# Two transformer layers with convolution, paged latent attention and Winograd-style feed-forwards

A Trainium2 kernel in raw Bass, and a series of changes to it. Each change is traced through the code, then its result is given.

SyncE loads inputs and streams weight units through a four-slot ring, while GpSimd gathers value rows. TensorE writes numbered tiles into PSUM: `slot_of` gives each tile a pair of banks, and the tile's last matmul adds one to `psum_full`; the Trainium skill's page "TensorE: Matmul & The Clock Gate" states that matmuls start and complete in program order. DVE waits for a tile with `full(t)`, reads it and adds one to `psum_free`, and TensorE's `free(t)` waits on that count before a slot is written again. ScalarE applies gains and computes squares, square roots and activation functions, with counting semaphores between it and DVE. DVE reads the norm tile `T_N0` first, because the column tiles are scaled by the `rstd` that comes from it.

## The inputs

The reference program's inputs, by name, type and shape:

~~~text
x_prompt: float32 [1, 512, 1024]
x_sample: float32 [8, 4, 1024]
cache_ckv: float32 [1, 160, 128, 256]
cache_kpe: float32 [1, 160, 128, 32]
state_conv: float32 [1, 8, 2, 512]
page_table: int32 [8, 16]
p_prompt: float32 [2, 1, 512, 256]
p_sample: float32 [2, 8, 4, 256]
norm_mix: float32 [2, 1024]
w_in_ab: float32 [1, 1024, 2208]
conv_w: float32 [1, 3, 512]
q_norm: float32 [1, 384]
w_uq: float32 [1, 384, 768]
kv_norm: float32 [1, 256]
w_uk: float32 [1, 256, 8, 64]
w_uv: float32 [1, 256, 8, 64]
w_out_ab: float32 [1, 1024, 1024]
w_in_c: float32 [1, 1024, 2048]
v_norm: float32 [1, 1024]
w_s: float32 [1, 8, 128, 128]
b_s: float32 [1, 8, 128]
w_out_c: float32 [1, 1024, 1024]
norm_ffn: float32 [2, 1024]
w_ff1: float32 [2, 1024, 4096]
w_ff2: float32 [2, 4096, 1024]
norm_ple: float32 [2, 1024]
w_ple_gate: float32 [2, 1024, 1024]
w_ple: float32 [2, 256, 1024]
norm_f: float32 [1024]
~~~

## The kernel

This version passes the check below. Parts that the changes do not touch are left out, as marked.

~~~python
from contextlib import ExitStack
import numpy as np
import concourse.bass as bass
from concourse import mybir
P = 128
D = 1024
KD = D // P
TP, NB, TD = 512, 8, 4
TS = NB * TD
T = TP + TS
TH = T // 2
CW, H, NOPE, ROPE, VD, R, QR = 512, 8, 64, 32, 64, 256, 384
PAGE, NPG, POOL, PAST = 128, 16, 160, 2048
DFF, PLE = 4096, 256
EPS = 1e-6
SCALE = float(NOPE + ROPE) ** -0.5
UNIT = 2048
SLOTS = 4
U_INAB, N_INAB = 0, 9
U_OUTAB = U_INAB + N_INAB
U_FFN = [U_OUTAB + 4, 0]
U_PLE = [U_FFN[0] + 32, 0]
U_INC = U_PLE[0] + 5
U_OUTC = U_INC + 8
U_FFN[1] = U_OUTC + 4
U_PLE[1] = U_FFN[1] + 32
N_UNITS = U_PLE[1] + 5
T_N0 = 2
T_COL = [0, 1, 3, 4, 5, 6, 7, 10, 11, 21, 22, 23, 24, 25, 26, 27, 28, 29]
T_NQ, T_NKV = 8, 9
T_UQ = 12
T_QL = T_UQ + 8
T_UK = 30
T_UV = T_UK + 4
T_OUTAB = T_UV + 4
T_N1 = T_OUTAB + 8
T_PP = [T_N1 + 1, 0]
T_NP = [T_PP[0] + 8, 0]
T_GATE = [T_NP[0] + 1, 0]
T_N3 = T_GATE[0] + 8
T_INC = T_N3 + 1
T_NV = T_INC + 16
T_SP = T_NV + 1
T_OUTC = T_SP + 16
# ... lines 45 to 48 left out
T_NF = T_GATE[1] + 8
H_OUTAB = 0
H_FFN = [8, 0]
H_GATE = [16, 0]
H_OUTC = 24
H_FFN[1] = 32
H_GATE[1] = 40
NPR = H * 4
ORDER = P1, P3, P2, P6, P5, P7, P4 = range(7)
READ = [P2, P6, P3, P7, P5, P4]
GROUPS = 32
BANKS = 6
def done(g, product):
    return 7 * g + product + 1
def slot_of(t):
    if t < T_OUTAB:
        return 2 if t == T_N0 else (0, 1, 3)[(t - (t > T_N0)) % 3]
    for l in (1, 0):
        if t >= T_PP[l] - 1:
            return (t - (T_PP[l] - 1) + 3) % 4 if t == T_PP[l] - 1 else (t - T_PP[l] + 3) % 4
    return (t - T_OUTAB) % 4
def tiles_through(u):
    for first, tile, per in ((U_PLE[1] + 1, T_GATE[1], 2), (U_PLE[1], T_PP[1], 8),
                             (U_OUTC, T_OUTC, 2), (U_INC, T_INC, 2), (U_PLE[0] + 1, T_GATE[0], 2),
                             (U_PLE[0], T_PP[0], 8), (U_OUTAB, T_OUTAB, 2)):
        if u >= first:
            return tile + per * (u - first + 1)
    return T_COL[2 * u + 1] + 1
def build(nc, a):
    F = mybir.dt.float32
    ACT = mybir.ActivationFunctionType
    ALU = mybir.AluOpType
    AX = mybir.AxisListType.X
    ctx = ExitStack()
    with ctx:
        def sb(name, shape, dt=F):
            return ctx.enter_context(nc.sbuf_tensor(name, shape, dt))
        def sem(name):
            return ctx.enter_context(nc.semaphore(name))
        h = sb("h", [P, KD, T])
        A = sb("A", [P, KD, T])
        B = sb("B", [P, KD, T])
        XIN, HID = (A, B), (B, A)
# ... lines 92 to 99 left out
        S = arena[:, 16192:26432]
# ... lines 101 to 107 left out
        psum = ctx.enter_context(nc.psum_tensor("psum", [P, 8, 512], F))
# ... lines 109 to 116 left out
        Q = arena[:, 0:4352].rearrange("p (h t) -> p h t", h=H)
# ... lines 118 to 123 left out
        PW = PAST + 32
# ... lines 125 to 143 left out
        K = A_flat[:, 0:4096].rearrange("p (h n) -> p h n", h=H)
# ... lines 145 to 149 left out
        UPS = TP + 2
        ups = lambda c, o, n: up[:, c % 2, UPS:UPS + 48].rearrange("p (b t) -> p b t", b=NB)[:, :, o:o + n]
        tok = lambda x: x.rearrange("p (b t) -> p b t", b=NB)
        rope = B
        stat = lambda g, i, n=1: small[:, 32 + 24 * g + i:32 + 24 * g + i + n]
        Pp = rbuf
# ... lines 156 to 159 left out
        pemb = S[:, 8448 + 512:8448 + 512 + 2 * T].rearrange("p (k t) -> p k t", k=2)
        quarter = lambda u, i, j: ring[:, u % SLOTS, :].rearrange("p (c j i m) -> p c j i m", c=4, j=2, i=2)[:, :, j, i, :]
        wsum = lambda g, n: S[:, 2048 * (g % 2):2048 * (g % 2) + 2048].rearrange("p (n c m) -> p n c m", n=4, c=4)[:, n - 1]
        work = lambda n: S[:, 4096 + TH * n:4096 + TH * n + TH]
        p1_of, c11_of, c12_of = (lambda g: work(g % 2)), (lambda g: work(2 + g % 2)), (lambda g: work(4 + g % 2))
        u2, u3, u4, c2 = work(6), work(7), work(8), work(9)
        stage_f = stage[:, :, :].rearrange("p c t -> p (c t)")
        XT = stage_f[:, 0:16 * TH].rearrange("p (n c t) -> p n c t", n=4, c=4)
        HT = stage_f[:, 16 * TH:32 * TH].rearrange("p (n c t) -> p n c t", n=4, c=4)
        bank = lambda g, n: psum[:, (7 * g + n) % BANKS, 0:TH]
        N1, N2 = slice(0, TH), slice(TH, T)
        slot = lambda t: psum[:, 2 * slot_of(t):2 * slot_of(t) + 2, :]
        halves = lambda x: x.rearrange("p (a t) -> p a t", a=2)
        pv = lambda t: slot(t)[:, :, 0:TH]
        w_loaded = [sem(f"w_loaded{i}") for i in range(SLOTS)]
        x_loaded = [sem(f"x_loaded{i}") for i in range(4)]
        gains_loaded = sem("gains_loaded")
        c_loaded = sem("c_loaded")
        attw_loaded = sem("attw_loaded")
        spw_loaded = sem("spw_loaded")
        pemb_loaded = sem("pemb_loaded")
        ids_loaded = sem("ids_loaded")
        vidx_loaded = sem("vidx_loaded")
        k_loaded = [sem(f"k_loaded{i}") for i in range(4)]
        v_loaded = [sem(f"v_loaded{i}") for i in range(2)]
        vidx_step = sem("vidx_step")
        consts = sem("consts")
        psum_full = sem("psum_full")
        psum_free = sem("psum_free")
        x_ready = sem("x_ready")
        sq_ready = sem("sq_ready")
        sum_step = sem("sum_step")
        var_ready = sem("var_ready")
        root_done = sem("root_done")
# ... lines 194 to 226 left out
        xt_ready = sem("xt_ready")
        ht_ready = sem("ht_ready")
        p1_read = sem("p1_read")
        dve_read = sem("dve_read")
        c11_ready = sem("c11_ready")
        c12_ready = sem("c12_ready")
        relu_done = sem("relu_done")
        hid11_ready = sem("hid11_ready")
        hid12_ready = sem("hid12_ready")
        hid2_ready = sem("hid2_ready")
        scale_ready = sem("scale_ready")
        stored = sem("stored")
        block = ctx.enter_context(nc.Block())
        @block.sync
        def _(sp):
            def unit(u):
                for l in range(2):
                    if U_FFN[l] <= u - SLOTS < U_PLE[l]:
                        sp.wait_ge(prod, done(GROUPS * l + u - SLOTS - U_FFN[l], P4))
                        break
                else:
                    if u >= SLOTS:
                        sp.wait_ge(psum_full, tiles_through(u - SLOTS))
                sp.dma_start(ring[:, u % SLOTS, :], a["weights"][u]).then_inc(w_loaded[u % SLOTS], 16)
            sp.dma_start(gains[:], a["gains"]).then_inc(gains_loaded, 16)
            xT = a["xT"].rearrange("(k p) t -> p k t", p=P)
            for i in range(4):
                sp.dma_start(h[:, 2 * i:2 * i + 2, :], xT[:, 2 * i:2 * i + 2, :]).then_inc(x_loaded[i], 16)
                if i == 0:
                    unit(0)
            unit(1)
            sp.dma_start(ident[:], a["ident"]).then_inc(c_loaded, 16)
            sp.dma_start(masks[:], a["masks"]).then_inc(c_loaded, 16)
            unit(2)
            sp.dma_start(rope[:, 4:6, :], a["rope"]).then_inc(c_loaded, 16)
            sp.dma_start(stt.rearrange("p c b t -> p (c b t)"), a["state"]).then_inc(c_loaded, 16)
            unit(3)
            sp.dma_start(arena[:, 4352:10496], a["attw"]).then_inc(attw_loaded, 16)
            sp.dma_start(vidx[:], a["vidx"]).then_inc(vidx_loaded, 16)
            sp.dma_start(pt[:], a["page_table"]).then_inc(ids_loaded, 16)
            sp.wait_ge(ids_loaded, 16)
            def keys(s):
                if s >= 4:
                    sp.wait_ge(k_scored, s // 2 - 1)
                _, pages = nc.values_load_multi_w_load_instructions(pt[0:1, 4 * s:4 * s + 4], engines=[sp.engine],
                                                                    min_val=0, max_val=POOL - 1)
                for bb in range(4):
                    sp.dma_start(kring[:, s % 4, bb, :, :].rearrange("p c n -> p (c n)"),
                                 a["keys"][bass.ds(pages[bb], 1), :, :].rearrange("o p n -> (o p) n"))\
                      .then_inc(k_loaded[s % 4], 16)
            for s in range(4):
                keys(s)
            for u in range(4, 9):
                unit(u)
            for s in range(4, 20):
                keys(s)
            for u in range(U_OUTAB, U_OUTAB + 4):
                unit(u)
            sp.wait_ge(dve_x, 4)
            sp.dma_start(a["ckvT"].rearrange("(k p) t -> p k t", p=P), ckv).then_inc(stored, 16)
            sp.wait_ge(conv_done, 1)
            sp.dma_start(a["kpeT"], ssum[64:96, :]).then_inc(stored, 16)
            sp.dma_start(a["convp"].rearrange("p c t -> p (c t)"), ctails[:, 0:8]).then_inc(stored, 16)
            sp.dma_start(a["convs"].rearrange("p c b t -> p (c b t)"), ctails[:, 8:72]).then_inc(stored, 16)
# ... lines 291 to 315 left out
        def _(pool):
            pool.memset(ones[:], 1.0).then_inc(consts, 1)
            pool.memset(up[:, :, 0:2], 0.0).then_inc(consts, 1)
            pool.wait_ge(vidx_loaded, 16)
            pool.tensor_scalar(vidx[:, 0, :], vidx[:, 0, :], 64, None, ALU.mult).then_inc(vidx_step, 1)
            pool.wait_ge(vidx_step, 1)
            pool.tensor_tensor(vidx[:, 0, :], vidx[:, 0, :], vidx[:, 1, :], ALU.add).then_inc(vidx_step, 1)
            pool.wait_ge(vidx_step, 2)
            rows = a["rows"].rearrange("o (i t) r -> (o i) (t r)", t=2)
            pool.wait_ge(psum_full, T_QL + 1)
            for s in range(16):
                if s >= 2:
                    pool.wait_ge(v_used, s - 1)
                for bb in range(4):
                    pool.indirect_dma_start(
                        vring[:, s % 2, bb, :], None, rows,
                        bass.IndirectOffsetOnAxis(ap=vidx[:, 0, 4 * s + bb:4 * s + bb + 1], axis=0))\
                        .then_inc(v_loaded[s % 2], 16)
        @block.tensor
        def _(pe):
            def free(t):
                if t >= 4:
                    pe.wait_ge(psum_free, t - 3 if t >= T_OUTAB else t - 2)
            def ones_tile(t, chunks):
                free(t)
                for n, c in enumerate(chunks):
                    for i in range(2):
                        last = pe.matmul(slot(t)[:, i, 0:TH], ones[:], c[:, TH * i:TH * i + TH],
                                         start=n == 0, stop=n == len(chunks) - 1)
                last.then_inc(psum_full, 1)
            def tile(t, lhs, x, ks, x_sem=None, x_base=0, q=None, q_tiles=0, q_x=0):
                if q is None:
                    free(t)
                else:
                    pe.wait_ge(psum_free, q * q_tiles + (t - 3))
                for k in range(ks):
                    if x_sem is not None:
                        pe.wait_ge(x_sem, x_base + k + 1 if q is None or not q_x else q * q_x + (x_base + k + 1))
                    for i in range(2):
                        w = lhs(k)
                        last = pe.matmul(slot(t)[0:w.shape[-1], i, 0:TH], w, x[:, k, TH * i:TH * i + TH],
                                         start=k == 0, stop=k == ks - 1)
                last.then_inc(psum_full, 1)
                return last
            def unit_tiles(u, t, n, x, x_sem, x_base, q=None, q_x=0):
                if q is None:
                    pe.wait_ge(w_loaded[u % SLOTS], 16 * (u // SLOTS + 1))
                else:
                    pe.wait_ge(w_loaded[u % SLOTS], q * 32 + 16 * (u // SLOTS + 1))
                w = ring[:, u % SLOTS, :].rearrange("p (k m) -> p k m", k=KD)
                for j in range(n):
                    tile(t + j, lambda k: w[:, k, j * P:(j + 1) * P], x, KD, x_sem, x_base, q, 16, q_x)
            def product(g, n, lhs, x, x_sem, x_at):
                if 7 * g + n >= BANKS:
                    gb, nb = divmod(7 * g + n - BANKS, 7)
                    if nb == P1:
                        pe.wait_ge(p1_read, gb + 1)
                    else:
                        pe.wait_ge(dve_read, 6 * gb + READ.index(nb) + 1)
                for c in range(4):
                    if x_sem is not None:
                        pe.wait_ge(x_sem, x_at(c))
                    end = pe.matmul(bank(g, n), lhs[:, c, :], x(c), start=c == 0, stop=c == 3)
                end.then_inc(prod, 1)
            def group(g, u, X, XS, x1, x2, x2_at, xs, xs_at):
                pe.wait_ge(w_loaded[u % SLOTS], 16 * (u // SLOTS + 1))
                product(g, P1, quarter(u, 0, 0), lambda c: X[:, 2 * c, N1], *x1)
                pe.wait_ge(wsum_ready, g + 1)
                product(g, P3, wsum(g, 4), lambda c: X[:, 2 * c + 1, N2], x2, lambda c: x2_at(c, 0))
                product(g, P2, quarter(u, 0, 1), lambda c: X[:, 2 * c + 1, N1], x2, lambda c: x2_at(c, 1))
                product(g, P6, wsum(g, 2), lambda c: XS[:, 1, c, :], xs, xs_at)
                product(g, P5, wsum(g, 1), lambda c: XS[:, 0, c, :], None, None)
                product(g, P7, wsum(g, 3), lambda c: XS[:, 2, c, :], None, None)
                product(g, P4, quarter(u, 1, 1), lambda c: XS[:, 3, c, :], None, None)
            def ffn(l):
                pe.wait_ge(psum_free, T_PP[l] - 1)
                for q in range(4):
                    for j in range(4):
# ... lines 394 to 396 left out
                        if q == 0 and j == 0:
                            pe.wait_ge(sum_step, 8 * (2 + 3 * l))
                            ones_tile(T_PP[l] - 1, [ssum[:, :]])
                    for j in range(4):
# ... lines 401 to 404 left out
            def banks_read(g, n):
                pe.wait_ge(p1_read, g + 1)
                pe.wait_ge(dve_read, 6 * g + n + 1)
            def ple(l):
                u = U_PLE[l]
                pe.wait_ge(pemb_loaded, 16 * (l + 1))
                pe.wait_ge(w_loaded[u % SLOTS], 16 * (u // SLOTS + 1))
                w = ring[:, u % SLOTS, :].rearrange("p (k m) -> p k m", k=2)
                for m in range(8):
                    if m == 1:
                        banks_read(GROUPS * (l + 1) - 1, READ.index(P4))
                    tile(T_PP[l] + m, lambda k: w[:, k, m * P:(m + 1) * P], pemb, 2)
                pe.wait_ge(sum_step, 8 * (3 + 3 * l))
                ones_tile(T_NP[l], [ssum[:, :]])
                for j in range(4):
                    unit_tiles(u + 1 + j, T_GATE[l] + 2 * j, 2, XIN[l], x_ready, 8 * (2 + 3 * l))
            def in_ab(n):
                u = n // 2
                if n % 2 == 0:
                    pe.wait_ge(w_loaded[u % SLOTS], 16 * (u // SLOTS + 1))
                w = ring[:, u % SLOTS, :].rearrange("p (k m) -> p k m", k=KD)
                tile(T_COL[n], lambda k: w[:, k, (n % 2) * P:(n % 2 + 1) * P], A, KD, x_ready, 0)
            in_ab(0)
            in_ab(1)
            pe.wait_ge(consts, 2)
            pe.wait_ge(sum_step, 8)
            ones_tile(T_N0, [ssum[:, :]])
            for n in range(2, 7):
                in_ab(n)
            pe.wait_ge(act_x, 5)
            ones_tile(T_NQ, [qsq[:, i, :] for i in range(3)])
            ones_tile(T_NKV, [qsq[:, i, :] for i in range(3, 5)])
            in_ab(7)
            in_ab(8)
            pe.wait_ge(attw_loaded, 16)
            pe.wait_ge(dve_x, 3)
            for m in range(8):
                tile(T_UQ + m, lambda k: wuq[:, k, m * P:(m + 1) * P], cq, 3)
            pe.wait_ge(qs_ready, 1)
            free(T_QL)
            qlat = slot(T_QL).rearrange("p a (c r) -> p a c r", c=4)
            for hd in range(H):
                rows = slice(64 * (hd % 2), 64 * (hd % 2) + 64)
                for c in range(3):
                    n = 96 if c < 2 else 64
                    pe.matmul(qlat[0:n, hd % 2, c, hd // 2 * 32:hd // 2 * 32 + 32], wukT[rows, hd // 2, 96 * c:96 * c + n],
                              qs[rows, hd // 2, :], start=True, stop=True)
            for c in range(2):
                last = pe.transpose(qlat[0:32, c, 3, :], ckv[:, c, TP:T], ident[:])
            last.then_inc(psum_full, 1)
            def score_pair(m):
# ... lines 456 to 467 left out
            def score_new(g):
                pe.wait_ge(sc_copied, 4 * g + 4)
                for c in range(3):
                    last = pe.matmul(psum[:, 4, 0:32], qx[:, c, P * g:P * g + P], knew[:, c, :],
                                     start=c == 0, stop=c == 2)
                last.then_inc(new_full, 1)
            def turn(g, n):
                m = 5 * g + n
                pe.wait_ge(s_exp, m + 1)
                if n >= 2:
                    pe.wait_ge(st_ready, m - 1)
                if n < 4:
                    for j in range(4):
                        first = 512 * n + 256 * (j // 2) + j % 2
                        last = pe.transpose(psum[:, 4 + n % 2, j * P:(j + 1) * P], Ps[:, first:first + 255:2], ident[:])
                else:
                    last = pe.transpose(psum[0:32, 4, 0:P], Ps[:, PAST:PW], ident[:])
                last.then_inc(st_full, 1)
            def values_pair(g, r):
                s = 8 * g + r
                pe.wait_ge(v_loaded[s % 2], 64 * (s // 2 + 1))
                if r == 0:
                    pe.wait_ge(st_ready, 5 * g + 5)
                for t in range(2):
                    for bb in range(4):
                        last = pe.matmul(psum[32 * bb:32 * bb + 32, 5, 0:R], PTs[:, 2 * r + t, 32 * bb:32 * bb + 32],
                                         vring[:, s % 2, bb, R * t:R * t + R], start=r == 0 and t == 0, stop=False)
                last.then_inc(v_used, 1)
            def values_new(g):
                for bb in range(4):
                    last = pe.matmul(psum[32 * bb:32 * bb + 32, 5, 0:R], PTs[0:32, 16, 32 * bb:32 * bb + 32],
                                     ckv_tok, start=False, stop=True)
                last.then_inc(o_full, 1)
            def turn_out(g):
                pe.wait_ge(oT_ready, g + 1)
                for c in range(2):
                    last = pe.transpose(psum[:, 5, c * P:(c + 1) * P], oT[:, c * P:(c + 1) * P], ident[:])
                last.then_inc(ot_full, 1)
# ... lines 506 to 529 left out
            def paged(n):
# ... lines 531 to 548 left out
                elif n == 33:
                    turn_out(1)
            pe.wait_ge(psum_free, T_OUTAB)
            for n in range(NPR + 2):
                if n < NPR:
# ... lines 554 to 591 left out
            ple(0)
            pe.wait_ge(sum_step, 32)
            ones_tile(T_N3, [ssum[:, :]])
            for j in range(8):
# ... lines 596 to 599 left out
            for g in range(8):
                t = T_SP + 2 * g
                free(t)
                for i in range(4):
                    pe.transpose(slot(t)[:, 0, i * P:(i + 1) * P], v[:, g, i * P:(i + 1) * P], ident[:])
                pe.transpose(slot(t)[0:32, 1, 0:P], v[:, g, TP:T], ident[:]).then_inc(psum_full, 1)
                t += 1
                pe.wait_ge(psum_free, t)
                for i in range(4):
                    pe.matmul(slot(t)[:, 0, i * P:(i + 1) * P], vtk[:, i, g * P:(g + 1) * P], wsM[:, g, :],
                              start=True, stop=True)
                pe.matmul(slot(t)[:, 1, 0:32], vts[:, g * P:(g + 1) * P], wsSM[:, g, :],
                          start=True, stop=True).then_inc(psum_full, 1)
            pe.wait_ge(psum_free, T_OUTC)
            for j in range(4):
                unit_tiles(U_OUTC + j, T_OUTC + 2 * j, 2, HID[1], None, 0)
            ffn(1)
            ple(1)
            pe.wait_ge(sum_step, 56)
            ones_tile(T_NF, [ssum[:, :]])
        @block.scalar
        def _(act):
            def norm_chunk(n, h_base, X, m):
                if h_base is not None:
                    act.wait_ge(h_done, h_base + m + 1)
                act.activation(X[:, m, :], h[:, m, :], ACT.Copy, scale=gain(n, m)).then_inc(x_ready, 1)
                if 8 * n + m >= 2:
                    act.wait_ge(sum_step, 8 * n + m - 1)
                act.activation(sq[:, m % 2, :], h[:, m, :], ACT.Square).then_inc(sq_ready, 1)
            def norm_in(n, h_base, last_reader, X):
                if last_reader:
                    act.wait_ge(psum_full, last_reader)
                for m in range(KD):
                    norm_chunk(n, h_base, X, m)
            def root(n, x):
                act.wait_ge(var_ready, n + 1)
                act.activation(x, x, ACT.Sqrt).then_inc(root_done, 1)
            def copy_p1(g):
                act.wait_ge(prod, done(g, P1))
                if g >= 2:
                    act.wait_ge(dve_read, 6 * (g - 2) + READ.index(P6) + 1)
                act.activation(p1_of(g), bank(g, P1), ACT.Copy).then_inc(p1_read, 1)
            def up_group(l, g, f, j):
                act.wait_ge(c11_ready, f + 1)
                act.activation(c11_of(f), c11_of(f), ACT.Relu).then_inc(relu_done, 1)
                act.wait_ge(relu_done, 2 * f + 1)
                act.activation(HID[l][:, 2 * j, N1], c11_of(f), ACT.Square).then_inc(hid11_ready, 1)
                act.wait_ge(c12_ready, f + 1)
                act.activation(c12_of(f), c12_of(f), ACT.Relu).then_inc(relu_done, 1)
                act.wait_ge(relu_done, 2 * f + 2)
                act.activation(HID[l][:, 2 * j, N2], c12_of(f), ACT.Square).then_inc(hid12_ready, 1)
            def hidden(l):
                for q in range(4):
                    for j in range(4):
                        copy_p1(GROUPS * l + 8 * q + j)
                        up_group(l, GROUPS * l + 8 * q + j, 16 * l + 4 * q + j, j)
                    for j in range(4):
                        copy_p1(GROUPS * l + 8 * q + 4 + j)
                        if q == 3 and j:
                            norm_chunk(2 + 3 * l, H_FFN[l], XIN[l], 2 * j - 2)
                            norm_chunk(2 + 3 * l, H_FFN[l], XIN[l], 2 * j - 1)
                norm_chunk(2 + 3 * l, H_FFN[l], XIN[l], 6)
                norm_chunk(2 + 3 * l, H_FFN[l], XIN[l], 7)
            def gates(l):
                for m in range(9):
                    if m < 8:
                        act.wait_ge(psum_free, T_GATE[l] + m + 1)
                        act.activation(rbuf[:, m % 2, :], rbuf[:, m % 2, :], ACT.Sigmoid).then_inc(act_x, 1)
                    if m:
                        norm_chunk(3 + 3 * l, H_GATE[l], HID[l], m - 1)
            act.wait_ge(gains_loaded, 16)
            for m in range(8):
                if m % 2 == 0:
                    act.wait_ge(x_loaded[m // 2], 16)
                act.activation(A[:, m, :], h[:, m, :], ACT.Copy, scale=gain(0, m)).then_inc(x_ready, 1)
            for m in range(8):
                if m >= 2:
                    act.wait_ge(sum_step, m - 1)
                act.activation(sq[:, m % 2, :], h[:, m, :], ACT.Square).then_inc(sq_ready, 1)
            root(0, rstd[:])
            for i in range(5):
                act.wait_ge(psum_free, max(T_COL[i] + 1, i + 2))
                act.activation(qsq[:, i, :], cq[:, i, :] if i < 3 else ckv[:, i - 3, :], ACT.Square).then_inc(act_x, 1)
            root(1, sq[:, 0, :])
            root(2, sq[:, 1, :])
            def raw(g, r):
                act.wait_ge(k_scored, 2 * (4 * g + r) + 2)
                if g:
                    act.wait_ge(st_full, 5)
                act.activation(Ps[:, 512 * r:512 * r + 512], psum[:, 4, :], ACT.Copy).then_inc(sc_copied, 1)
            def soft(g, n):
                act.wait_ge(s_max, g + 1)
                piece = Ps[:, 512 * n:512 * n + 512] if n < 4 else Ps[:, PAST:PW]
                act.activation(piece, piece, ACT.Exp, bias=stat(g, 8), scale=SCALE if n < 4 else 1.0,
                               accum_out=stat(g, 11 + n)).then_inc(s_exp, 1)
            def out_scaled(g):
                act.wait_ge(o_full, g + 1)
                act.wait_ge(s_inv, g + 1)
                if g:
                    act.wait_ge(ot_full, 1)
                act.activation(oT, psum[:, 5, 0:R], ACT.Copy, scale=stat(g, 10)).then_inc(oT_ready, 1)
            def paged(n):
                if n < 16 and n % 4 == 3:
                    raw(1, n // 4)
                elif n == 16:
                    out_scaled(0)
                elif 17 <= n < 22:
                    soft(1, n - 17)
                elif n == 32:
                    out_scaled(1)
# ... lines 710 to 736 left out
            for m in range(16):
                act.wait_ge(psum_free, T_INC + m + 1)
                dst = stage[:, 8 + m, :] if m < 8 else v[:, m - 8, :]
                act.activation(dst, rbuf[:, m % 2, :], ACT.Gelu).then_inc(act_x, 1)
            act.wait_ge(psum_full, T_NV)
            act.wait_ge(act_x, 5 + 8 + 16)
            for m in range(8):
                act.activation(A[:, m, :], v[:, m, :], ACT.Square).then_inc(act_x, 1)
            root(5, sq[:, 0, :])
            norm_in(4, H_OUTC, T_NV + 1, XIN[1])
# ... lines 747 to 751 left out
        def _(dve):
# ... lines 753 to 755 left out
            def link(ins):
                links[0] += 1
                ins.then_inc(chain, 1)
                dve.wait_ge(chain, links[0])
            def sum_sq(n, m):
                dve.wait_ge(sq_ready, 8 * n + m + 1)
                if m:
                    dve.wait_ge(sum_step, 8 * n + m)
                    dve.tensor_tensor(ssum[:], ssum[:], sq[:, m % 2, :], ALU.add).then_inc(sum_step, 1)
                else:
                    dve.tensor_copy(ssum[:], sq[:, 0, :]).then_inc(sum_step, 1)
            def norm_root(n, t, x, width):
                full(t)
                dve.tensor_scalar(halves(x), pv(t), 1.0 / width, EPS, ALU.mult, ALU.add).then_inc(var_ready, 1)
                dve.wait_ge(var_ready, n + 1)
                dve.nop().then_inc(psum_free, 1)
                dve.wait_ge(root_done, n + 1)
                dve.reciprocal(x, x).then_inc(rstd_done, 1)
                dve.wait_ge(rstd_done, n + 1)
            def add_h(t0, base, n, l):
                for m in range(8):
# ... lines 777 to 781 left out
                    dve.wait_ge(h_done, base + m + 1)
                    dve.nop().then_inc(psum_free, 1)
                    if m:
                        sum_sq(n, m - 1)
                        if m % 2 == 0:
                            dve.wait_ge(x_ready, 8 * (1 + 3 * l) + m)
                            token_sums(XIN[l], XT, m // 2 - 1, xt_ready)
                dve.wait_ge(x_ready, 8 * (1 + 3 * l) + 8)
                token_sums(XIN[l], XT, 3, xt_ready)
                sum_sq(n, 7)
# ... lines 792 to 803 left out
            def token_sums(X, XS, c, ready):
                link(dve.tensor_tensor(XS[:, 0, c, :], X[:, 2 * c, N2], X[:, 2 * c, N1], ALU.subtract))
                link(dve.tensor_tensor(XS[:, 1, c, :], X[:, 2 * c + 1, N2], XS[:, 0, c, :], ALU.subtract))
                dve.tensor_tensor(XS[:, 3, c, :], X[:, 2 * c + 1, N1], XS[:, 1, c, :], ALU.subtract)
                link(dve.tensor_tensor(XS[:, 2, c, :], X[:, 2 * c + 1, N2], X[:, 2 * c, N2], ALU.subtract))
                dve.nop().then_inc(ready, 1)
            def add_up(out, g, n, more, freed=True):
                ins = dve.tensor_tensor(out, bank(g, n), more, ALU.add)
                if freed:
                    ins.then_inc(dve_read, 1)
                    dve.wait_ge(dve_read, 6 * g + READ.index(n) + 1)
                else:
                    link(ins)
# ... lines 817 to 841 left out
            def up_group(l, g, f, j, mid=None):
                X = HID[l]
                def square(half):
                    link(dve.scalar_tensor_tensor(X[:, 2 * j + 1, half], c2, 0.0, c2, ALU.max, ALU.mult))
                    dve.nop().then_inc(hid2_ready, 1)
# ... lines 847 to 853 left out
            def down_group(l, g, j):
                def add(m, half, x):
                    link(dve.tensor_tensor(x, x, rstd[:, half], ALU.mult))
                    link(dve.tensor_tensor(h[:, m, half], h[:, m, half], x, ALU.add))
                combine(g, c11_of(g), c12_of(g), lambda: add(2 * j, N1, c11_of(g)), lambda: add(2 * j, N2, c12_of(g)),
                        lambda: add(2 * j + 1, N2, c2), lambda: add(2 * j + 1, N1, c2))
            def scale(l):
                t = T_PP[l] - 1
                full(t)
                dve.tensor_scalar(halves(rstd[:]), pv(t), 1.0 / D, EPS, ALU.mult, ALU.add).then_inc(scale_ready, 1)
                dve.wait_ge(scale_ready, 2 * l + 1)
                dve.nop().then_inc(psum_free, 1)
                dve.reciprocal(rstd[:], rstd[:]).then_inc(scale_ready, 1)
                dve.wait_ge(scale_ready, 2 * l + 2)
# ... lines 868 to 882 left out
            def ple(l, n_root, n):
                for m in range(8):
                    full(T_PP[l] + m)
                    dve.tensor_copy(halves(pp[:, m, :]), pv(T_PP[l] + m)).then_inc(psum_free, 1)
                norm_root(n_root, T_NP[l], rstd[:], D)
                for m in range(9):
                    if m < 8:
                        t = T_GATE[l] + m
                        full(t)
                        dve.tensor_tensor(halves(rbuf[:, m % 2, :]), pv(t), halves(rstd[:]), ALU.mult)\
                           .then_inc(psum_free, 1)
                    if m:
                        k = m - 1
                        dve.wait_ge(act_x, (5 if l == 0 else 5 + 8 + 24) + k + 1)
                        dve.wait_ge(h_done, H_GATE[l] + k - 7)
                        link(dve.tensor_tensor(pp[:, k, :], pp[:, k, :], rbuf[:, k % 2, :], ALU.mult))
# ... lines 899 to 901 left out
                sum_sq(n, 7)
            dve.wait_ge(consts, 2)
            for m in range(8):
                sum_sq(0, m)
            norm_root(0, T_N0, rstd[:], D)
            def scaled(n, out):
                full(T_COL[n])
                dve.tensor_tensor(halves(out), pv(T_COL[n]), halves(rstd[:]), ALU.mult).then_inc(psum_free, 1)
            def conv(c):
                hc, gc, gb = (stg[:, (3 * c + i) % 4, :] for i in range(3))
                b = c % 2
                dve.wait_ge(psum_free, T_COL[3 * c + 8] + 1)
                link(dve.tensor_tensor(up[:, b, 2:UPS], gc[:, 0:TP], hc[:, 0:TP], ALU.mult))
                link(dve.tensor_copy(ups(c, 0, 2), stt[:, c, :, :]))
# ... lines 916 to 927 left out
            def raw_max(g, r):
                dve.wait_ge(sc_copied, 4 * g + r + 1)
                link(dve.tensor_reduce(stat(g, r), Ps[:, 512 * r:512 * r + 512], AX, ALU.max))
            def soft_max(g):
                dve.wait_ge(new_full, g + 1)
                link(dve.scalar_tensor_tensor(Ps[:, PAST:PW], psum[:, 4, 0:32], SCALE, smask[:, g, :],
                                              ALU.mult, ALU.add))
                link(dve.tensor_reduce(stat(g, 4), Ps[:, PAST:PW], AX, ALU.max))
                link(dve.tensor_reduce(stat(g, 5), stat(g, 0, 4), AX, ALU.max))
                link(dve.tensor_scalar(stat(g, 6), stat(g, 5), SCALE, stat(g, 4), ALU.mult, ALU.max))
                link(dve.tensor_scalar(stat(g, 8), stat(g, 6), -1.0, None, ALU.mult))
                dve.nop().then_inc(s_max, 1)
            def turned(g, n):
                m = 5 * g + n
                dve.wait_ge(st_full, m + 1)
                if n < 4:
                    dve.tensor_copy(PTs[:, 4 * n:4 * n + 4, :],
                                    psum[:, 4 + n % 2, :].rearrange("p (a n) -> p a n", a=4)).then_inc(st_ready, 1)
                else:
                    dve.tensor_copy(PTs[0:32, 16, :], psum[0:32, 4, 0:P]).then_inc(st_ready, 1)
            def inverse(g):
                dve.wait_ge(s_exp, 5 * g + 5)
                link(dve.tensor_reduce(stat(g, 9), stat(g, 11, 5), AX, ALU.add))
                dve.reciprocal(stat(g, 10), stat(g, 9)).then_inc(s_inv, 1)
            def out_turned(g):
                dve.wait_ge(ot_full, g + 1)
                dve.tensor_copy(olat[:, :, P * g:P * g + P], psum[:, 5, 0:R].rearrange("p (c r) -> p c r", c=2))\
                   .then_inc(ol_ready, 1)
            def paged(n):
                if n < 16 and n % 4 == 3:
                    raw_max(1, n // 4)
                elif n == 16:
                    soft_max(1)
                elif n == 17:
                    out_turned(0)
                elif 18 <= n < 23:
                    if n == 18:
                        dve.wait_ge(o_full, 1)
                    turned(1, n - 18)
                elif n == 23:
                    inverse(1)
                elif n == 33:
                    out_turned(1)
            for n in range(6):
                scaled(n, cq[:, n, :] if n < 3 else ckv[:, n - 3, :] if n < 5 else kx)
            scaled(6, stg[:, 0, :])
            dve.wait_ge(gains_loaded, 16)
            dve.wait_ge(c_loaded, 64)
            norm_root(1, T_NQ, sq[:, 0, :], QR)
            for i in range(3):
                link(dve.scalar_tensor_tensor(cq[:, i, :], cq[:, i, :], qgain(i), sq[:, 0, :], ALU.mult, ALU.mult))
            dve.nop().then_inc(dve_x, 3)
            norm_root(2, T_NKV, sq[:, 1, :], R)
            for i in range(2):
                link(dve.scalar_tensor_tensor(ckv[:, i, :], ckv[:, i, :], kvgain(i), sq[:, 1, :], ALU.mult, ALU.mult))
            dve.nop().then_inc(dve_x, 1)
            scaled(7, stg[:, 1, :])
            scaled(8, stg[:, 2, :])
            link(dve.tensor_tensor(rbuf[64:96, 0, :], kx[0:32, :], rope[0:32, 4, :], ALU.mult))
            link(dve.tensor_tensor(rbuf[64:96, 1, :], kx[32:64, :], rope[32:64, 5, :], ALU.mult))
            link(dve.tensor_tensor(ssum[64:96, :], rbuf[64:96, 0, :], rbuf[64:96, 1, :], ALU.add))
            for c in range(4):
                full(T_UQ + c)
                link(dve.tensor_copy(qs[:, c, :], slot(T_UQ + c)[:, 1, TH - TS:TH]))
                link(dve.tensor_copy(halves(Q[0:64, 2 * c, :]), pv(T_UQ + c)[0:64]))
                link(dve.tensor_copy(halves(Q[0:64, 2 * c + 1, :]), pv(T_UQ + c)[64:128]))
                dve.nop().then_inc(psum_free, 1)
            dve.nop().then_inc(qs_ready, 1)
            for c in range(2):
                for s in range(2):
                    t = T_UQ + 4 + 2 * c + s
                    full(t)
                    link(dve.tensor_tensor(halves(rbuf[:, s, :]), pv(t), halves(rope[:, 4 + s, :]), ALU.mult))
                    dve.nop().then_inc(psum_free, 1)
                for j in range(4):
                    link(dve.tensor_tensor(Q[64:96, 4 * c + j, :], rbuf[32 * j:32 * j + 32, 0, :],
# ... lines 1004 to 1014 left out
            link(dve.tensor_copy(ckv_tok.rearrange("p (c r) -> p c r", c=2), qlat[0:32, :, 3, :]))
            dve.nop().then_inc(psum_free, 1)
            link(dve.tensor_copy(knew[0:96, 0, :], ckv[0:96, 0, TP:T]))
            link(dve.tensor_copy(knew[0:32, 1, :], ckv[96:128, 0, TP:T]))
# ... lines 1019 to 1036 left out
            for c in range(4):
                full(T_UK + c)
                link(dve.tensor_copy(K[0:64, 2 * c, :], slot(T_UK + c)[0:64, 0, :]))
                link(dve.tensor_copy(K[0:64, 2 * c + 1, :], slot(T_UK + c)[64:128, 0, :]))
                dve.nop().then_inc(psum_free, 1)
            for i in range(4):
                turned(0, i)
                full(T_UV + i)
                dve.tensor_copy(vtok[:, i, :], slot(T_UV + i)[:, 0, :]).then_inc(psum_free, 1)
            dve.wait_ge(psum_free, T_OUTAB)
            turned(0, 4)
            inverse(0)
# ... lines 1049 to 1082 left out
            for m in range(16):
                t = T_INC + m
                full(t)
                if m >= 2:
                    dve.wait_ge(act_x, 5 + 8 + m - 1)
                dve.tensor_tensor(halves(rbuf[:, m % 2, :]), pv(t), halves(rstd[:]), ALU.mult).then_inc(psum_free, 1)
            dve.wait_ge(spw_loaded, 48)
            for g in range(8):
# ... lines 1091 to 1096 left out
            for g in range(8):
# ... lines 1098 to 1101 left out
                link(dve.tensor_copy(vts[:, g * P:(g + 1) * P], slot(t)[0:32, 1, 0:P]))
                dve.nop().then_inc(psum_free, 1)
                t += 1
                full(t)
# ... lines 1106 to 1111 left out
                link(dve.tensor_tensor(HID[1][:, g, :], rbuf[:, 0, :], u, ALU.mult))
                dve.nop().then_inc(psum_free, 1)
            dve.wait_ge(stored, 80)
            weight_sums(GROUPS, 0)
# ... lines 1116 to 1119 left out
            norm_root(7, T_NF, rstd[:], D)
            dve.wait_ge(x_ready, 56)
            for m in range(8):
                dve.tensor_tensor(A[:, m, :], A[:, m, :], rstd[:], ALU.mult).then_inc(dve_x, 1)
OUTS = {"yT": (D, T), "ckvT": (R, T), "kpeT": (ROPE, T), "convp": (P, 4, 2), "convs": (P, 4, NB, 2), "vT": (D, TS)}
def lay_out(i):
    n = {k: np.asarray(v) for k, v in i.items()}
    f = np.float32
    def chunks(w, k):
        return w.reshape(k, P, -1).transpose(1, 0, 2).reshape(P, -1)
    def units(w):
        return [chunks(w[:, c:c + 256], KD) for c in range(0, w.shape[1], 256)]
# ... lines 1132 to 1137 left out
    def ffn_ple(l):
        out = []
        for q in range(4):
            out += units(n["w_ff1"][l][:, D * q:D * q + D]) + units(n["w_ff2"][l][D * q:D * q + D])
        return out + [chunks(n["w_ple"][l], 2)] + units(n["w_ple_gate"][l])
# ... lines 1143 to 1167 left out
    pos = np.concatenate([np.arange(TP), PAST + np.tile(np.arange(TD), NB)]).astype(f)
# ... lines 1169 to 1176 left out
    out = {
# ... lines 1178 to 1183 left out
        "vidx": np.stack([np.concatenate([np.repeat(ids.reshape(16, 2, 4)[:, j].reshape(1, -1), 64, 0) for j in range(2)], 0),
                          np.tile(r[:, None] % 64, (1, 64)).astype(np.int32)], 1),
# ... lines 1186 to 1189 left out
        "wsS": np.tile(ws[:, :TD, :TD].transpose(2, 0, 1), (NB, 1, NB)),
        "wsT": ws.transpose(2, 0, 1),
        "bias": np.concatenate([n["b_s"][0], np.tile(n["b_s"][0][:, :TD], (1, NB))], 1).reshape(1, -1),
    }
    return {k: np.ascontiguousarray(x) for k, x in out.items()}
def kernel(**inputs):
# ... lines 1196 to 1199 left out
    aps = {k: nc.dram_tensor(f"in_{k}", x.shape, mybir.dt.from_np(x.dtype), kind="ExternalInput").ap()
           for k, x in arrays.items()}
    for k, shape in OUTS.items():
        aps[k] = nc.dram_tensor(f"out_{k}", shape, mybir.dt.float32, kind="ExternalOutput").ap()
# ... lines 1204 to 1212 left out
~~~

## The check

Each version is built for the chip and then run in the instruction-level simulator with its race detector on. The run must end, and the outputs must be finite and agree with the reference within bounds. A version can fail by a data race (a PSUM bank conflict among them), a semaphore race, a deadlock, NaN or inf, wrong values, a read of memory that it has not written, or a refusal by the build. The simulator fills memory that was never written with NaN and refuses most reads of bytes that still belong to an earlier tile.

## Change 1, to the kernel above

~~~diff
--- before.py
+++ after.py
@@ -25,8 +25,8 @@
 U_FFN[1] = U_OUTC + 4
 U_PLE[1] = U_FFN[1] + 32
 N_UNITS = U_PLE[1] + 5
-T_N0 = 2
-T_COL = [0, 1, 3, 4, 5, 6, 7, 10, 11, 21, 22, 23, 24, 25, 26, 27, 28, 29]
+T_N0 = 0
+T_COL = [1, 2, 3, 4, 5, 6, 7, 10, 11, 21, 22, 23, 24, 25, 26, 27, 28, 29]
 T_NQ, T_NKV = 8, 9
 T_UQ = 12
 T_QL = T_UQ + 8
~~~

The change renumbers the first three tiles, giving `T_N0` index 0 and the first two entries of `T_COL` indices 1 and 2, while the TensorE program keeps its order. Two things are to be checked: whether `full(T_N0)` holds `norm_root` until the matmuls of `ones_tile(T_N0, ...)` have finished, and whether `free(t)` still counts enough `psum_free` increments before each slot is rewritten.

TensorE still issues `in_ab(0)`, now tile 1, then `in_ab(1)`, now tile 2, and only then `ones_tile(T_N0, [ssum[:, :]])`, now tile 0. `full(T_N0)` waits for `psum_full` at 1, and the end of tile 1 supplies that. `slot_of(0)` is slot 2, banks 4 and 5; tiles 1 and 2 write slots 0 and 1.

The ones matmuls also stand behind `pe.wait_ge(sum_step, 8)`. DVE makes that eighth increment in `sum_sq(0, 7)` and goes straight on to `norm_root`. Whichever comes last, the eighth `sum_step` or the first `psum_full`, DVE's `tensor_scalar` then reads `pv(T_N0)`, and nothing holds it for the ones matmuls.

For `free(t)`, DVE frees tiles in index order, so `psum_free` is t + 1 after tile t. Tiles 1, 2 and 3 take slots 0, 1 and 3 for the first time. `free(4)` waits for 2, past tile 1 in slot 0, and `free(5)` for 3, past tile 2 in slot 1. The reuse counts hold, but `norm_root` reads banks that no instruction has written.

Verdict: it reads memory that it has not written, or goes out of bounds.

Result: the version read memory that it had not written, or went out of bounds.

~~~text
RuntimeError: Attempt to read data for psum tensor psum (id: 1) accessed memory that's uninitialized
~~~

## Change 2, to the kernel above

~~~diff
--- before.py
+++ after.py
@@ -25,8 +25,8 @@
 U_FFN[1] = U_OUTC + 4
 U_PLE[1] = U_FFN[1] + 32
 N_UNITS = U_PLE[1] + 5
-T_N0 = 2
-T_COL = [0, 1, 3, 4, 5, 6, 7, 10, 11, 21, 22, 23, 24, 25, 26, 27, 28, 29]
+T_N0 = 0
+T_COL = [1, 2, 3, 4, 5, 6, 7, 10, 11, 21, 22, 23, 24, 25, 26, 27, 28, 29]
 T_NQ, T_NKV = 8, 9
 T_UQ = 12
 T_QL = T_UQ + 8
@@ -62,7 +62,7 @@
     return 7 * g + product + 1
 def slot_of(t):
     if t < T_OUTAB:
-        return 2 if t == T_N0 else (0, 1, 3)[(t - (t > T_N0)) % 3]
+        return (0, 1, 3)[t % 3]
     for l in (1, 0):
         if t >= T_PP[l] - 1:
             return (t - (T_PP[l] - 1) + 3) % 4 if t == T_PP[l] - 1 else (t - T_PP[l] + 3) % 4
@@ -172,8 +172,7 @@
         halves = lambda x: x.rearrange("p (a t) -> p a t", a=2)
         pv = lambda t: slot(t)[:, :, 0:TH]
         w_loaded = [sem(f"w_loaded{i}") for i in range(SLOTS)]
-        x_loaded = [sem(f"x_loaded{i}") for i in range(4)]
-        gains_loaded = sem("gains_loaded")
+        x_loaded = sem("x_loaded")
         c_loaded = sem("c_loaded")
         attw_loaded = sem("attw_loaded")
         spw_loaded = sem("spw_loaded")
@@ -239,6 +238,12 @@
         block = ctx.enter_context(nc.Block())
         @block.sync
         def _(sp):
+            sp.dma_start(h[:], a["xT"].rearrange("(k p) t -> p k t", p=P)).then_inc(x_loaded, 16)
+            sp.dma_start(gains[:], a["gains"]).then_inc(c_loaded, 16)
+            sp.dma_start(ident[:], a["ident"]).then_inc(c_loaded, 16)
+            sp.dma_start(masks[:], a["masks"]).then_inc(c_loaded, 16)
+            sp.dma_start(rope[:, 4:6, :], a["rope"]).then_inc(c_loaded, 16)
+            sp.dma_start(stt.rearrange("p c b t -> p (c b t)"), a["state"]).then_inc(c_loaded, 16)
             def unit(u):
                 for l in range(2):
                     if U_FFN[l] <= u - SLOTS < U_PLE[l]:
@@ -248,19 +253,8 @@
                     if u >= SLOTS:
                         sp.wait_ge(psum_full, tiles_through(u - SLOTS))
                 sp.dma_start(ring[:, u % SLOTS, :], a["weights"][u]).then_inc(w_loaded[u % SLOTS], 16)
-            sp.dma_start(gains[:], a["gains"]).then_inc(gains_loaded, 16)
-            xT = a["xT"].rearrange("(k p) t -> p k t", p=P)
-            for i in range(4):
-                sp.dma_start(h[:, 2 * i:2 * i + 2, :], xT[:, 2 * i:2 * i + 2, :]).then_inc(x_loaded[i], 16)
-                if i == 0:
-                    unit(0)
-            unit(1)
-            sp.dma_start(ident[:], a["ident"]).then_inc(c_loaded, 16)
-            sp.dma_start(masks[:], a["masks"]).then_inc(c_loaded, 16)
-            unit(2)
-            sp.dma_start(rope[:, 4:6, :], a["rope"]).then_inc(c_loaded, 16)
-            sp.dma_start(stt.rearrange("p c b t -> p (c b t)"), a["state"]).then_inc(c_loaded, 16)
-            unit(3)
+            for u in range(4):
+                unit(u)
             sp.dma_start(arena[:, 4352:10496], a["attw"]).then_inc(attw_loaded, 16)
             sp.dma_start(vidx[:], a["vidx"]).then_inc(vidx_loaded, 16)
             sp.dma_start(pt[:], a["page_table"]).then_inc(ids_loaded, 16)
@@ -334,7 +328,9 @@
         @block.tensor
         def _(pe):
             def free(t):
-                if t >= 4:
+                if t in (T_N0 + 1, T_N0 + 2):
+                    pe.wait_ge(psum_free, t - 1)
+                elif t >= 3:
                     pe.wait_ge(psum_free, t - 3 if t >= T_OUTAB else t - 2)
             def ones_tile(t, chunks):
                 free(t)
@@ -418,18 +414,16 @@
                 ones_tile(T_NP[l], [ssum[:, :]])
                 for j in range(4):
                     unit_tiles(u + 1 + j, T_GATE[l] + 2 * j, 2, XIN[l], x_ready, 8 * (2 + 3 * l))
+            pe.wait_ge(consts, 2)
+            pe.wait_ge(sum_step, 8)
+            ones_tile(T_N0, [ssum[:, :]])
             def in_ab(n):
                 u = n // 2
                 if n % 2 == 0:
                     pe.wait_ge(w_loaded[u % SLOTS], 16 * (u // SLOTS + 1))
                 w = ring[:, u % SLOTS, :].rearrange("p (k m) -> p k m", k=KD)
                 tile(T_COL[n], lambda k: w[:, k, (n % 2) * P:(n % 2 + 1) * P], A, KD, x_ready, 0)
-            in_ab(0)
-            in_ab(1)
-            pe.wait_ge(consts, 2)
-            pe.wait_ge(sum_step, 8)
-            ones_tile(T_N0, [ssum[:, :]])
-            for n in range(2, 7):
+            for n in range(7):
                 in_ab(n)
             pe.wait_ge(act_x, 5)
             ones_tile(T_NQ, [qsq[:, i, :] for i in range(3)])
@@ -667,18 +661,12 @@
                         act.activation(rbuf[:, m % 2, :], rbuf[:, m % 2, :], ACT.Sigmoid).then_inc(act_x, 1)
                     if m:
                         norm_chunk(3 + 3 * l, H_GATE[l], HID[l], m - 1)
-            act.wait_ge(gains_loaded, 16)
-            for m in range(8):
-                if m % 2 == 0:
-                    act.wait_ge(x_loaded[m // 2], 16)
-                act.activation(A[:, m, :], h[:, m, :], ACT.Copy, scale=gain(0, m)).then_inc(x_ready, 1)
-            for m in range(8):
-                if m >= 2:
-                    act.wait_ge(sum_step, m - 1)
-                act.activation(sq[:, m % 2, :], h[:, m, :], ACT.Square).then_inc(sq_ready, 1)
+            act.wait_ge(x_loaded, 16)
+            act.wait_ge(c_loaded, 80)
+            norm_in(0, None, 0, XIN[0])
             root(0, rstd[:])
             for i in range(5):
-                act.wait_ge(psum_free, max(T_COL[i] + 1, i + 2))
+                act.wait_ge(psum_free, T_COL[i] + 1)
                 act.activation(qsq[:, i, :], cq[:, i, :] if i < 3 else ckv[:, i - 3, :], ACT.Square).then_inc(act_x, 1)
             root(1, sq[:, 0, :])
             root(2, sq[:, 1, :])
@@ -971,8 +959,7 @@
             for n in range(6):
                 scaled(n, cq[:, n, :] if n < 3 else ckv[:, n - 3, :] if n < 5 else kx)
             scaled(6, stg[:, 0, :])
-            dve.wait_ge(gains_loaded, 16)
-            dve.wait_ge(c_loaded, 64)
+            dve.wait_ge(c_loaded, 80)
             norm_root(1, T_NQ, sq[:, 0, :], QR)
             for i in range(3):
                 link(dve.scalar_tensor_tensor(cq[:, i, :], cq[:, i, :], qgain(i), sq[:, 0, :], ALU.mult, ALU.mult))
~~~

The change makes `T_N0` tile 0, issues it before the `in_ab` tiles, rotates early tiles over three slots, and merges the input loads under `x_loaded` and `c_loaded`. Two things are to be checked: whether the `psum_free` waits in `free(t)` cover the last read of each reused slot, and whether `c_loaded` at 80 and `x_loaded` at 16 cover every load their waiters read.

TensorE issues `ones_tile(T_N0, [ssum[:, :]])` and then `in_ab(0)` to `in_ab(6)`, so tiles 0 to 7 go out in index order into slots 0, 1, 3, 0, 1, 3, 0, 1. DVE runs `norm_root(0, T_N0, rstd[:], D)` and then the `scaled` calls, so it frees in the same order, and `psum_free` is t + 1 once tile t is read. Tiles 1 and 2 take unused slots; their waits for 0 and 1 need tile 0 alone. From tile 3, below `T_OUTAB`, the wait is t - 2, the count after the read of tile t - 3, which is the slot's previous occupant.

`c_loaded` receives five loads: `gains`, `ident`, `masks`, `rope` and `state`, which make 5 × 16 = 80. `x_loaded` receives the single load of `h`, 16. The Trainium skill's page "DMA: Bandwidth & Descriptors" says that only the full increment means all data has landed, and both waits ask for the whole total. ScalarE waits for both before `norm_in`, and DVE waits for 80 before `qgain(i)` and `rope`. ScalarE's `T_COL[i] + 1` is i + 2, the count after `scaled` writes chunk i.

Verdict: it passes the check.

Result: the version passed the check.

## Change 3, to the kernel above

~~~diff
--- before.py
+++ after.py
@@ -62,7 +62,7 @@
     return 7 * g + product + 1
 def slot_of(t):
     if t < T_OUTAB:
-        return 2 if t == T_N0 else (0, 1, 3)[(t - (t > T_N0)) % 3]
+        return (0, 1, 3)[t % 3]
     for l in (1, 0):
         if t >= T_PP[l] - 1:
             return (t - (T_PP[l] - 1) + 3) % 4 if t == T_PP[l] - 1 else (t - T_PP[l] + 3) % 4
~~~

The change makes `slot_of` rotate every tile below `T_OUTAB`, `T_N0` included, over slots 0, 1 and 3, leaving `free` as it is. Two things are to be checked: whether tile 3 starts writing its slot only after DVE has read tile 0, and whether the `psum_free` value awaited for tile 4 implies that tile 1 has been read, given the order in which DVE frees tiles.

`T_N0` is still 2, so `(0, 1, 3)[t % 3]` puts tiles 0, 1, 2, 3 and 4 in slots 0, 1, 3, 0 and 1. Tile 3 shares banks 0 and 1 with tile 0. `free(3)` waits for nothing, because its condition is `if t >= 4:`. After `ones_tile(T_N0, [ssum[:, :]])`, TensorE goes into `in_ab(2)`, whose waits on `w_loaded` and `x_ready` say nothing about DVE's reads.

DVE meanwhile runs `norm_root` on `T_N0`, waits for ScalarE's `root_done`, takes the reciprocal, and only then reads tile 0 in `scaled(0, ...)`. Its `full(0)` waits for `psum_full` at 1, met long before. TensorE's writes of tile 3 into bank 0 and DVE's read of tile 0 there are unordered, and the column's result is also overwritten.

DVE frees `T_N0`, then tile 0, then tile 1. `free(4)` waits for 2, which covers `T_N0` and tile 0, while slot 1 still holds tile 1, freed at 3. That is a second fault; tile 3 precedes tile 4 on TensorE, so slot 0 is hit first.

Verdict: it fails with a data race.

Result: the version failed with a data race.

~~~text
PsumBankConflict: PSUM bank conflict (core 0): DVE READ(psum) and the earlier PE WRITE(psum) both use PSUM bank 0, partitions 0-31, and nothing orders them: the earlier instruction is PE instruction #45 and engine DVE is only synchronized with PE instructions through #34. Two engines may not access one 2048-byte PSUM bank within the same 32-partition quadrant at the same time, reads included and whether or not their bytes overlap (here partitions 0-127 on PE and 0-127 on DVE): the bank is one single-ported RAM per partition and the hardware does not arbitrate. On trn2 the NEFF runs to completion and NRT reports TRAINIUM_NC_ERROR_TYPE_PSUM_COLLISION (NRT_EXEC_COMPLETED_WITH_ERR, code 1004), a colliding read can return corrupted data and a colliding Activation or DVE write is mostly dropped; measured for every pairing of a PE write, an Activation read or write and a DVE read or write in one block, clean across quadrants and across banks. Order the two with a semaphore wait, or put them on different banks. (neuron-cc's scheduler fences such pairs, in a pass concourse does not run; Tile serializes the accesses to each PSUM bank.)
[cut]
~~~

## Change 4, on top of change 2

~~~diff
--- before.py
+++ after.py
@@ -328,9 +328,7 @@
         @block.tensor
         def _(pe):
             def free(t):
-                if t in (T_N0 + 1, T_N0 + 2):
-                    pe.wait_ge(psum_free, t - 1)
-                elif t >= 3:
+                if t >= 3:
                     pe.wait_ge(psum_free, t - 3 if t >= T_OUTAB else t - 2)
             def ones_tile(t, chunks):
                 free(t)
~~~

The change removes from `free` the branch that made tiles `T_N0 + 1` and `T_N0 + 2` wait on `psum_free`, leaving the wait for tiles from 3 up. Two things are to be checked: whether tiles 1 and 2 go to slots that no earlier unread tile occupies, and whether the `psum_free` wait for tile 3 covers `norm_root`'s read of `T_N0` from the slot they share.

In the version it starts from, `T_N0` is 0 and `slot_of` is `(0, 1, 3)[t % 3]`. Tile 0 takes slot 0 (banks 0 and 1), tile 1 takes slot 1 (banks 2 and 3), and tile 2 takes slot 3 (banks 6 and 7). TensorE issues `ones_tile(T_N0, [ssum[:, :]])`, `in_ab(0)` and `in_ab(1)` in that order. Tiles 1 and 2 are the first writers of their banks, so no result can be lost there, and DVE's read of tile 0 uses other banks. Neither tile needs a wait.

Tile 3 returns to slot 0, and `free(3)` waits for `psum_free` at 1. DVE's first increment is the `nop` in `norm_root(0, T_N0, rstd[:], D)`, placed after `dve.wait_ge(var_ready, n + 1)`, and the `tensor_scalar` that reads `pv(T_N0)` raises `var_ready` on completion. The read has therefore ended. It needs `psum_full` at 1, which tile 0 alone supplies, so holding tile 3 closes no circle. From tile 4, below `T_OUTAB`, the wait t - 2 is the count after tile t - 3, because DVE frees tiles in index order.

Verdict: it passes the check.

Result: the version passed the check.

## Change 5, to the kernel above

~~~diff
--- before.py
+++ after.py
@@ -62,7 +62,7 @@
     return 7 * g + product + 1
 def slot_of(t):
     if t < T_OUTAB:
-        return 2 if t == T_N0 else (0, 1, 3)[(t - (t > T_N0)) % 3]
+        return (0, 1, 3)[t % 3]
     for l in (1, 0):
         if t >= T_PP[l] - 1:
             return (t - (T_PP[l] - 1) + 3) % 4 if t == T_PP[l] - 1 else (t - T_PP[l] + 3) % 4
@@ -334,7 +334,9 @@
         @block.tensor
         def _(pe):
             def free(t):
-                if t >= 4:
+                if t in (T_N0 + 1, T_N0 + 2):
+                    pe.wait_ge(psum_free, t - 1)
+                elif t >= 3:
                     pe.wait_ge(psum_free, t - 3 if t >= T_OUTAB else t - 2)
             def ones_tile(t, chunks):
                 free(t)
~~~

The change rotates all tiles below `T_OUTAB`, `T_N0` included, over slots 0, 1 and 3, and makes the two tiles after `T_N0` wait for `psum_free` at `t - 1`. Two things are to be checked: whether each wait in `free` covers DVE's read of the tile three earlier in the same slot, and whether DVE can reach the counts awaited for tiles 3 and 4 without those tiles.

`T_N0` is 2, so tiles 0 to 6 take slots 0, 1, 3, 0, 1, 3, 0. DVE frees `T_N0` first, then tiles 0, 1, 3, 4 and on, which puts `psum_free` at 1, 2, 3, 4, 5. Tile 3 reuses tile 0's slot and waits for 2, the count after tile 0. Tile 4 reuses tile 1's slot and waits for 3, the count after tile 1. Tile 5 reuses the slot of `T_N0`, read at count 1, and waits for 3. From tile 6, below `T_OUTAB`, the previous occupant is tile t - 3, read at count t - 2, which is the value awaited.

For the counts 2 and 3, DVE runs `norm_root(0, T_N0, rstd[:], D)`, `scaled(0, ...)` and `scaled(1, ...)`. Their `full` waits need `psum_full` at 3 at most, supplied by tiles 0, 1 and 2, all issued before TensorE stops at `free(3)`. In between DVE waits for `root_done`, which ScalarE gives in `root(0, rstd[:])` after `var_ready` at 1, with no tile involved. TensorE is released by work that does not wait for tiles 3 or 4.

Verdict: it passes the check.

Result: the version passed the check.
